# A change to a kernel

A Trainium2 kernel in raw Bass. Each change is traced through the code before it is run; then its result is given, and at the end why.

## The inputs

From the reference program:

~~~python
D_MODEL = 1024
BATCH = 1
SEQ = 256
DEPTH = 1
N_MIXERS = 4
MIX_WIDTH = D_MODEL // 4
HEAD_DIM = 64
N_HEADS = MIX_WIDTH // HEAD_DIM
CHUNK = 64
ROPE_THETA = 10000.0
NORM_EPS = 1e-6
NEG_INF = -1e30
CONV_W = 4
NSA_KV_GROUPS = 2
NSA_HPG = N_HEADS // NSA_KV_GROUPS
KV_WIDTH = NSA_KV_GROUPS * HEAD_DIM
CMP_LEN = 32
CMP_STRIDE = 16
SEL_BLOCK = 64
SEL_TOPK = 16
WINDOW = 512
WIN_QBLOCK = 128
SEL_QBLOCK = 32
FORCE_BONUS = 1e3
PEER_HEADS = 8
PEER_NKEYS = 128
PEER_EXPERTS = PEER_NKEYS * PEER_NKEYS
PEER_QDIM = 256
PEER_TOPK = 16
PEER_TCHUNK = 128
IN_WIDTHS = (
    MIX_WIDTH, MIX_WIDTH, MIX_WIDTH, MIX_WIDTH,
    MIX_WIDTH, MIX_WIDTH, MIX_WIDTH, N_HEADS, N_HEADS, MIX_WIDTH,
    MIX_WIDTH, KV_WIDTH, KV_WIDTH, KV_WIDTH, KV_WIDTH, KV_WIDTH, KV_WIDTH, 3 * N_HEADS,
    MIX_WIDTH, MIX_WIDTH, MIX_WIDTH, MIX_WIDTH,
)
IN_OFFSETS = tuple(int(v) for v in np.cumsum(IN_WIDTHS)[:-1])
N_IN = sum(IN_WIDTHS)
~~~

The reference program's inputs, by name, type and shape:

~~~text
x: float32 [1, 256, 1024]
norm1_g: float32 [1, 1024]
w_in: float32 [1, 1024, 4116]
hgrn_lb: float32 [1, 256]
hgrn_onorm_g: float32 [1, 256]
mlstm_conv_w: float32 [1, 4, 512]
mlstm_conv_b: float32 [1, 512]
mlstm_gate_b: float32 [1, 8]
mlstm_onorm_g: float32 [1, 256]
nsa_qnorm_g: float32 [1, 64]
nsa_knorm_g: float32 [1, 3, 64]
nsa_cmp_pe: float32 [1, 2, 32, 64]
nsa_cmp_w: float32 [1, 2, 2048, 64]
ret_onorm_g: float32 [1, 256]
w_up: float32 [1, 4, 256, 1024]
w_gate: float32 [1, 4, 1024, 1024]
w_out: float32 [1, 1024, 1024]
norm2_g: float32 [1, 1024]
peer_wq: float32 [1, 1024, 2048]
peer_keys: float32 [1, 8, 2, 128, 128]
peer_u: float32 [1, 16384, 1024]
peer_v: float32 [1, 16384, 1024]
~~~

## The kernel

This version passes the check below. Parts that the changes do not touch are left out, as marked.

~~~python
from contextlib import ExitStack
import concourse.bass as bass
from concourse import mybir
F32 = mybir.dt.float32
BF16 = mybir.dt.bfloat16
U32 = mybir.dt.uint32
ALU = mybir.AluOpType
ACT = mybir.ActivationFunctionType
AX = mybir.AxisListType.X
P = 128
T = 256
NT = T // P
D = 1024
KD = D // P
H = 4
HD = 64
NCMP = 15
CMPL = 32
CMPS = 16
CMPR = 3 * 16 + NCMP
PH = 8
PK = 16
NK = 128
# ... lines 24 to 27 left out
UNIT = 2048
WSLOTS = 3
GROUP = 2
NG = NK // GROUP
URING = 4
TB = 8
NJ = NK // 2
# ... lines 35 to 41 left out
RET, HG, ML, NSA = 3, 0, 1, 2
# ... lines 43 to 51 left out
OUT_UNIT = UP_UNIT + 4
WQ_UNIT = OUT_UNIT + 4
# ... lines 54 to 59 left out
AV = {n: i for i, n in enumerate(["hg", "ret", "ml", "cmp", "sel", "win"])}
def offsets(table):
    out, at = {}, 0
# ... lines 63 to 66 left out
def bcast(ap, n):
    return ap.unsqueeze(ap.ndim).to_broadcast([*ap.shape, n])
def repeat(ap, n, axis=1):
    shape = [*ap.shape]
    shape.insert(axis, n)
    return ap.unsqueeze(axis).to_broadcast(shape)
def build(nc, x, w_in, w_cmp, w_gate, w_up, w_out, wq, keys, u_tab, v_tab, g2, late, front, params, out):
# ... lines 74 to 76 left out
    with ExitStack() as ctx:
        def sem(name):
            return ctx.enter_context(nc.semaphore(name))
        TOP = 53200
        arena = ctx.enter_context(nc.sbuf_tensor("arena", [P, TOP], F32))
        ps = ctx.enter_context(nc.psum_tensor("ps", [P, 8, 512], F32))
# ... lines 83 to 85 left out
            def take(self, n):
                a = self.at
                self.at += n
                assert self.at <= self.end, (self.at, self.end)
                return arena[:, a:a + n]
        hbuf = arena[:, 0:NK * T].rearrange("p (j t) -> p j t", t=T)
        peer = Region(NK * T, TOP)
        uring = peer.take(URING * GROUP * D).rearrange("p (s j n) -> p s j n", s=URING, j=GROUP)
        whi = peer.take(GROUP * D).bitcast(BF16).rearrange("p (s j n) -> p s j n", s=2, j=GROUP)
        wlo = peer.take(GROUP * D).bitcast(BF16).rearrange("p (s j n) -> p s j n", s=2, j=GROUP)
        xhi = peer.take(D).bitcast(BF16).rearrange("p (k t) -> p k t", k=KD)
        xlo = peer.take(D).bitcast(BF16).rearrange("p (k t) -> p k t", k=KD)
        ahi = xhi.rearrange("p k t -> p (k t)")[:, 0:2 * GROUP * T].rearrange("p (s j t) -> p s j t", s=2, j=GROUP)
# ... lines 99 to 106 stand in the diff
        g2_sb = peer.take(KD)
        rt = Region(16384, 32768)
        qT = arena[:, 12288:16384].rearrange("p (c t) -> p c t", t=T)
        xn2T = rt.take(KD * T).rearrange("p (k t) -> p k t", k=KD)
# ... lines 111 to 122 left out
        zs = rt.take(32)
# ... lines 124 to 134 left out
        front_sb = fr.take(n_front)
        par_sb = fr.take(n_par)
# ... lines 137 to 147 left out
        small = fr.take(512)
        def const(name):
            o, n = (off_late if name in off_late else off_front)[name]
            return (late_sb if name in off_late else front_sb)[:, o:o + n]
        def par(name):
            o, n = off_par[name]
            return par_sb[:, o:o + n]
        ident = const("ident")
        xs1 = arena[:, 5 * UNIT:6 * UNIT].rearrange("p (a n) -> p a n", a=NT)
        xs2 = rt_big.rearrange("p (a n) -> p a n", a=NT)
# ... lines 158 to 168 left out
        kcp = [fm_h.rearrange("p w n -> p (w n)"), hgr[:, 7168:8192]]
        wcmp = hgr[:, 3072:7168].rearrange("p (l n) -> p l n", l=CMPL)
        cmpx = bufA[0:CMPR, 0:2 * HD]
# ... lines 172 to 190 left out
        kcs = small[0:NCMP, 128:384].rearrange("p (w n) -> p w n", w=2)
        cmpS = sqb[:, 0:128]
        cmpT = sqb[:, 128:256]
        kcn = bufA[0:NCMP, 1024:1280]
        kcT = bufA[:, 1280:1312]
        pcT = bufB[0:NCMP, 0:1024]
        wslot = lambda n: wring[:, n % WSLOTS, :]
        wpart = lambda m, w: wparts[:, SPLIT.index(m) % WSLOTS, w, :]
        unit_size = lambda m: KD * 48 if m == SMALL else UNIT
        def head_norm(o):
# ... lines 201 to 207 stand in the diff
        rms_ready, root_ready, xs_ready = sem("rms_ready"), sem("root_ready"), sem("xs_ready")
        xt_full, xn_ready = sem("xt_full"), sem("xn_ready")
        proj_full, proj_done = sem("proj_full"), sem("proj_done")
        hg_logs, hg_sigs, hg_q_ready = sem("hg_logs"), sem("hg_sigs"), sem("hg_q_ready")
        hg_d_ready, hg_e_ready = sem("hg_d_ready"), sem("hg_e_ready")
        hg_qe_ready, hg_ke_ready = sem("hg_qe_ready"), sem("hg_ke_ready")
        hg_full, hg_copied = sem("hg_full"), sem("hg_copied")
        qk_ms_ready, qk_root = sem("qk_ms_ready"), sem("qk_root")
        qk_normed, rope_pool, roped, kdup_ready, qn_ready = (sem("qk_normed"), sem("rope_pool"), sem("roped"),
                                                             sem("kdup_ready"), sem("qn_ready"))
        tr_full, tr_taken = sem("tr_full"), sem("tr_taken")
        av_full, av_taken = sem("av_full"), sem("av_taken")
        o_square, o_ms, o_root, o_ready = sem("o_square"), sem("o_ms"), sem("o_root"), sem("o_ready")
        ret_full, ret_a_ready = sem("ret_full"), sem("ret_a_ready")
        conv_done, conv_sig, conv_ready = sem("conv_done"), sem("conv_sig"), sem("conv_ready")
        ml_f, ml_logs, ml_rows = sem("ml_f"), sem("ml_logs"), sem("ml_rows")
        ml_bc_full, ml_d_ready, ml_e_ready, ml_full, ml_w_ready = (
            sem("ml_bc_full"), sem("ml_d_ready"), sem("ml_e_ready"), sem("ml_full"), sem("ml_w_ready"))
        sig_ready, gate_ready = sem("sig_ready"), sem("gate_ready")
        kcp_ready, cmp_full, cmp_out, kc_ms, kc_root, kc_ready = (
            sem("kcp_ready"), sem("cmp_full"), sem("cmp_out"), sem("kc_ms"), sem("kc_root"), sem("kc_ready"))
        cs_full, cs_ready, ce_ready, pc_ready = sem("cs_full"), sem("cs_ready"), sem("ce_ready"), sem("pc_ready")
        att_full, att_max, att_exp = sem("att_full"), sem("att_max"), sem("att_exp")
        up_full, up_mul, up_add = sem("up_full"), sem("up_mul"), sem("up_add")
        y_full, y_taken = sem("y_full"), sem("y_taken")
        xhi_ready, xlo_ready = sem("xhi_ready"), sem("xlo_ready")
        whi_ready, wlo_ready = sem("whi_ready"), sem("wlo_ready")
        cmp_loaded, cmp_copied, cmp_sorted = sem("cmp_loaded"), sem("cmp_copied"), sem("cmp_sorted")
        q_full, q_done, s_full, s_done = sem("q_full"), sem("q_done"), sem("s_full"), sem("s_done")
        vals_ready, g_exp, routed = sem("vals_ready"), sem("g_exp"), sem("routed")
        hi_ready, lo_first, lo_ready = sem("hi_ready"), sem("lo_first"), sem("lo_ready")
        ahi_ready, alo_ready = sem("ahi_ready"), sem("alo_ready")
        group_full, gelu_done = sem("group_full"), sem("gelu_done")
        oh_ready, g_full, g_taken, y2_full, y2_ready = (sem("oh_ready"), sem("g_full"), sem("g_taken"),
                                                        sem("y2_full"), sem("y2_ready"))
# ... lines 243 to 252 left out
            else:
                eng.wait_ge(lo_ready, n - 2 * GROUP)
# ... lines 255 to 263 stand in the diff
                        sp.wait_ge(*stream[n - WSLOTS][1])
                    else:
# ... lines 266 to 271 stand in the diff
                if n == WQ_UNIT + 1:
                    sp.wait_ge(up_add, 12)
                    sp.wait_ge(up_mul, 16)
                    for s in range(URING):
                        sp.dma_start(uring[:, s], u_tab[s].rearrange("p (j n) -> p j n", j=GROUP)
                                     ).then_inc(u_loaded[s], 16)
            sp.wait_ge(*stream[N_UNITS - WSLOTS][1])
            sp.dma_start(wslot(N_UNITS), keys).then_inc(w_loaded[N_UNITS % WSLOTS], 16)
            for a in range(NT):
                sp.wait_ge(y2_ready, a + 1)
                sp.dma_start(out[a * P:(a + 1) * P, :], xres[:, a, :]).then_inc(stored, 16)
            sp.wait_ge(stored, 16 * NT)
        @block.tensor
# ... lines 285 to 293 stand in the diff
            def mm3(o, sta, mov, start, stop):
                mm(o, sta[0], mov[0], start=start, stop=False)
                mm(o, sta[0], mov[1], start=False, stop=False)
                return mm(o, sta[1], mov[0], start=False, stop=stop)
# ... lines 298 to 310 stand in the diff
                        else:
                            last = mm(o, w[:, k, c], x[:, k, :], start=(k == 0), stop=(k == KD - 1))
                return last
            def token_tiles(bank, m, x):
                w = wslot(m).rearrange("p (k n) -> p k n", k=KD) if m not in SPLIT else parts(m)
# ... lines 316 to 329 left out
            def proj(u):
                wait_unit(u)
                if u >= 2:
                    pe.wait_ge(proj_done, u - 1)
                b = u % 2
                x = xn_parts if u in SPLIT else xn1
                if u == SMALL:
                    w = wslot(u)[:, 0:unit_size(u)].rearrange("p (k n) -> p k n", k=KD)
                    for k in range(KD):
                        mm(ps[0:36, b, 0:T], w[:, k, 0:36], x[:, k, :], start=(k == 0), stop=(k == KD - 1))
                    for a in range(NT):
                        for k in range(KD):
# ... lines 342 to 348 stand in the diff
            def gate(i):
                u = N_PROJ + i
                wait_low(pe, u)
                pe.wait_ge(proj_done, u - 1)
                feature_tiles(u % 2, u, xn_parts).then_inc(proj_full, 1)
            def hg_level(li):
                if li == 0:
                    pe.wait_ge(hg_sigs, 1)
                    pe.wait_ge(hg_q_ready, 1)
                    q, k = hg_q, hg_k
                else:
                    pe.wait_ge(hg_qe_ready, li)
                    pe.wait_ge(hg_ke_ready, li)
                    q, k = hg_qe[:, li % 2, :], hg_ke[:, li % 2, :]
                if li >= 2:
                    pe.wait_ge(hg_copied, li - 1)
                b = 2 + 2 * (li % 2)
                for f in range(2):
                    for par_ in range(2):
                        r = slice(64 * par_, 64 * par_ + 64)
                        if LEVELS[li] == 128:
                            last = mm(ps[:, b + par_, f * P:(f + 1) * P], k[r, f * T:f * T + P],
                                      q[r, f * T + P:f * T + T], start=True, stop=True)
                            continue
                        for st in range(2):
                            c = f * T + st * P
                            last = mm(ps[:, b + par_, c:c + P], k[r, c:c + P], q[r, c:c + P],
                                      start=True, stop=True)
                last.then_inc(hg_full, 1)
            def av(name, weights, values, blocks=None):
                n = AV[name]
                if n >= 1:
                    pe.wait_ge(av_taken, n)
# ... lines 382 to 423 left out
            def att_av(name, n, a, taken):
                pe.wait_ge(tr_taken, taken)
                if a == 0:
                    pe.wait_ge(av_taken, AV[name])
                p = att_p[n % 2].rearrange("p (s h n) -> p s h n", s=2, h=H)
                c0 = 512 if name == "sel" else 640
                for h in range(H):
                    g = c0 - 0 + (h // 2) * HD
                    for s in range(a + 1):
                        last = mm(ps[:, 7, a * 256 + h * HD:a * 256 + (h + 1) * HD], p[:, s, h, :],
                                  tmv[:, s, g:g + HD], start=(s == 0), stop=(s == a))
                if a == 1:
                    last.then_inc(av_full, 1)
# ... lines 437 to 447 stand in the diff
            proj(8), hg_level(6)
            proj(9), proj(10)
            hg_level(7), hg_level(8)
            proj(11)
# ... lines 452 to 481 left out
            proj(14), proj(15), proj(16)
            pe.wait_ge(conv_ready, 1)
            pe.wait_ge(ml_d_ready, 1)
# ... lines 485 to 496 stand in the diff
                for h in range(H):
                    for s in range(a + 1):
# ... lines 499 to 520 stand in the diff
                    f, r = h // 2, slice(64 * (h % 2), 64 * (h % 2) + 64)
                    last = mm(ps[:, 4 + h % 2, a * 32 + f * 16:a * 32 + f * 16 + NCMP],
# ... lines 523 to 529 stand in the diff
                for h in range(H):
                    c = (a * H + h) * 16
                    last = tp(ps[0:NCMP, 6, h * P:(h + 1) * P], cmpT[:, c:c + NCMP], ident)
# ... lines 533 to 539 stand in the diff
                for h in range(H):
                    last = mm(ps[:, 7, a * 256 + h * HD:a * 256 + (h + 1) * HD],
                              pcT[:, (a * H + h) * P:(a * H + h + 1) * P],
# ... lines 543 to 571 stand in the diff
                w = wslot(UP_UNIT + i).rearrange("p (k n) -> p k n", k=2)
                for c in range(4):
# ... lines 574 to 589 left out
            for q in range(4):
                wait_unit(OUT_UNIT + q)
                if q == 0:
                    pe.wait_ge(up_add, 12)
# ... lines 594 to 607 stand in the diff
            for u in range(8):
                a, c4 = u // 4, u % 4
# ... lines 610 to 616 left out
            def u_group(s, g, gelus=True):
                if gelus:
                    pe.wait_ge(gelu_done, g - 1)
                for j in range(GROUP):
                    columns_low(pe, g * GROUP + j + 1)
                    for k in range(KD):
                        o = ps[:, s % 2, j * T:(j + 1) * T]
                        h_, l_ = whi[:, s % 2, j, k * P:(k + 1) * P], wlo[:, s % 2, j, k * P:(k + 1) * P]
                        mm(o, h_, xhi[:, k, :], start=(k == 0), stop=False)
                        mm(o, h_, xlo[:, k, :], start=False, stop=False)
                        last = mm(o, l_, xhi[:, k, :], start=False, stop=(k == KD - 1))
                last.then_inc(group_full, 1)
            def spread(s, n):
# ... lines 630 to 641 stand in the diff
            tr_begin("i")
            for w in range(2):
                for a in range(NT):
                    last = tp(ps[:, 6, w * T + a * P:w * T + (a + 1) * P], picked[:, w, a, :], ident)
            last.then_inc(tr_full, 1)
            tr_begin("g")
# ... lines 648 to 653 stand in the diff
                    u_group(s, i * 4 + s)
            def v_group(s, g, first=False, final=False):
                pe.wait_ge(alo_ready, g + 1)
                b = s % 2
                for j in range(GROUP):
                    columns_low(pe, g * GROUP + NK + j + 1)
                    for a in range(NT):
                        ah, al = ahi[:, b, j, a * P:(a + 1) * P], alo[:, b, j, a * P:(a + 1) * P]
                        st, en = first and j == 0, final and j == GROUP - 1
# ... lines 663 to 682 left out
        def _(act):
            act_fn = nc.scalar.activation
            count = [0]
            def link(ins):
                count[0] += 1
                ins.then_inc(act_done, 1)
                act.wait_ge(act_done, count[0])
            def signal(ins, s, value):
                ins.then_inc(s, 1)
                act.wait_ge(s, value)
            def w_high(m):
# ... lines 694 to 700 left out
                act_fn(wpart(m, 0), wslot(m), ACT.Copy).then_inc(whi_ready, 1)
            def x_high(n, dst, src):
                for i in range(2):
                    act.wait_ge(xn_ready, 2 * n + i + 1)
                    act_fn(dst[:, 4 * i:4 * i + 4, :], src[:, 4 * i:4 * i + 4, :], ACT.Copy
                           ).then_inc(xhi_ready, 1)
            def evacuate(u):
# ... lines 708 to 710 left out
                if u in (0, 1):
                    dst, src = fm_h[:, u, :], b
                elif u in (2, 3, 4, 5):
                    dst, src = tm[:, :, (u - 2) * 256:(u - 1) * 256], by_token
                elif u in (6, 7):
                    dst, src = fm_m[:, 2 * (u - 6):2 * (u - 6) + 2, :].rearrange("p f t -> p (f t)"), b
                elif u == 8:
                    dst, src = fm_c.rearrange("p w t -> p (w t)"), b
                elif u == SMALL:
                    act_fn(rows[0:4, 3, :], b[0:4, 0:T], ACT.Copy)
                    act_fn(rows[0:4, 4, :], b[32:36, 0:T], ACT.Copy)
                    dst, src = tmg[:, :, 768:780], b[:, T:T + 24].rearrange("p (a n) -> p a n", a=NT)
                elif u in (10, 11, 12, 13):
                    dst, src = tmv[:, :, (u - 10) * 256:(u - 9) * 256], by_token
                elif u in (14, 15, 16):
                    dst, src = tmg[:, :, (u - 14) * 256:(u - 13) * 256], by_token
# ... lines 727 to 729 left out
            def gate(i):
                u = N_PROJ + i
                act.wait_ge(proj_full, u + 1)
                m, k = ORDER[i // 4], 2 * (i % 4)
                signal(act_fn(gates[:, m, k:k + 2, :].rearrange("p k t -> p (k t)"), ps[:, u % 2, :],
                              ACT.Sigmoid), proj_done, u + 1)
                if u + WSLOTS in SPLIT:
                    w_high(u + WSLOTS)
            def hg_exp(li):
# ... lines 739 to 743 left out
                L = LEVELS[li]
# ... lines 745 to 767 left out
            def root(ready, at, dst, src, s):
                act.wait_ge(ready, at)
                signal(act_fn(dst, src, ACT.Sqrt), s, at)
# ... lines 771 to 790 left out
            act.wait_ge(av_full, AV["hg"] + 1)
# ... lines 792 to 796 left out
            act.wait_ge(av_full, AV["ret"] + 1)
# ... lines 798 to 807 left out
            signal(act_fn(bufB, bufB, ACT.Exp), ml_e_ready, 1)
            signal(act_fn(sgb.rearrange("p a n -> p (a n)"), tmg.rearrange("p a n -> p (a n)"), ACT.Sigmoid),
# ... lines 810 to 828 stand in the diff
                take_turned(f"pc{a}", pcT[:, a * 512:(a + 1) * 512], ps[0:NCMP, 6, :])
            def att_exps(n, a):
# ... lines 831 to 835 left out
                                  accum_out=zsum[:, 1 + n // 2, a * H + h:a * H + h + 1])
                signal(last, att_exp, n + 1)
# ... lines 838 to 865 stand in the diff
            def high(s, at):
                act.wait_ge(u_loaded[s % 4], at)
                for j in range(GROUP):
                    act_fn(whi[:, s % 2, j], uring[:, s % 4, j], ACT.Copy).then_inc(hi_ready, 1)
            high(0, 16)
            high(1, 16)
            for u in range(8):
                act.wait_ge(q_full, u + 1)
                act_fn(qT[:, 2 * u:2 * u + 2, :].rearrange("p c t -> p (c t)"), ps[:, u % 2, :], ACT.Copy
                       ).then_inc(q_done, 1)
            for u in range(8):
                act.wait_ge(s_full, u + 1)
                act_fn(s_sb[:, u // 4, 4 * (u % 4):4 * (u % 4) + 4, :].rearrange("p c n -> p (c n)"),
                       ps[:, 2 + u % 4, :], ACT.Copy).then_inc(s_done, 1)
# ... lines 880 to 882 left out
            def u_step(i, s, table=u_tab, skip=0):
                g = i * 4 + s
                act.wait_ge(group_full, g + 1)
                act_fn(hbuf[:, bass.ds(g * GROUP, GROUP), :].rearrange("p j t -> p (j t)"), ps[:, s % 2, :],
                       ACT.Gelu).then_inc(gelu_done, 1)
                high(s + 2, i * 16 + (16 if s < 2 else 32))
                columns_low(act, g * GROUP + 2 * GROUP)
                reload(table, g + 1 + URING - skip, (s + 1) % URING)
            columns_low(act, GROUP)
# ... lines 892 to 903 stand in the diff
                    u_step(i, s)
            for g in range(NG - 8, NG):
                late_ = g + 1 + URING >= NG
                u_step(g // 4, g % 4, v_tab if late_ else u_tab, NG if late_ else 0)
# ... lines 908 to 914 left out
            def v_step(i, s, loads=True):
                g = i * 4 + s
                act.wait_ge(group_full, g + NG + 1)
# ... lines 918 to 935 left out
        def _(dve):
            v = nc.vector
            count = [0]
            def link(ins):
                count[0] += 1
                ins.then_inc(dve_done, 1)
                dve.wait_ge(dve_done, count[0])
            def signal(ins, s, value):
# ... lines 944 to 952 stand in the diff
                link(v.reciprocal(st[:, 6:8], st[:, 4:6]))
                for a in range(NT):
                    signal(v.tensor_scalar(xs[:, a, :], xres[:, a, :], st[:, 6 + a:7 + a], None, ALU.mult),
                           xs_ready, 2 * n + a + 1)
# ... lines 957 to 961 left out
                for i in range(2):
                    dve.wait_ge(xhi_ready, 2 * n + i + 1)
                    c = slice(4 * i, 4 * i + 4)
                    signal(v.tensor_tensor(low[:, c, :], dst[:, c, :], high[:, c, :], ALU.subtract),
                           xlo_ready, 2 * n + i + 1)
# ... lines 967 to 975 stand in the diff
                c = slice(f * T, (f + 1) * T)
                link(v.tensor_tensor_scan(hg_bc[:, c], const("reset"), hg_d[:, 0, c], 0.0, ALU.mult, ALU.add))
            link(v.tensor_tensor(hg_tot, hg_bc[:, 63::256], hg_bc[:, 127::256], ALU.add))
# ... lines 979 to 981 left out
            def hg_diff(li):
                if li >= 3:
                    dve.wait_ge(hg_e_ready, li - 2)
                L = LEVELS[li]
# ... lines 986 to 989 left out
                if L < 64:
                    ins = v.tensor_tensor(d4, b4, mid.to_broadcast([P, n, 2, L]), ALU.subtract)
                else:
                    ins = v.tensor_tensor(d4[:, :, 0, :], b4[:, :, 0, :],
# ... lines 994 to 1003 left out
            def hg_copy(li):
                dve.wait_ge(hg_full, li + 1)
                b = 2 + 2 * (li % 2)
                if LEVELS[li] == 128:
                    ins = v.tensor_copy(hg_off.rearrange("p (r n) -> p r n", r=2), ps[:, b:b + 2, 0:256])
                else:
                    mask = repeat(const("level")[:, li * P:(li + 1) * P].bitcast(U32), 4)
                    for r in range(2):
                        ins = v.copy_predicated(hg_a[:, 512 * r:512 * (r + 1)].rearrange("p (c n) -> p c n", c=4),
# ... lines 1013 to 1061 left out
            for f in range(4):
                link(v.tensor_scalar(cv[:, f, :], fm_m[:, f, :], cw[:, 4 * f + 3:4 * f + 4], cb[:, f:f + 1],
                                     ALU.mult, ALU.add))
                for back in range(1, 4):
                    ins = v.scalar_tensor_tensor(cv[:, f, back:T], fm_m[:, f, 0:T - back],
# ... lines 1067 to 1071 left out
            def out_norm(n, src, dst, gain):
# ... lines 1073 to 1076 left out
                ins = v.tensor_tensor(head_norm(dst), head_norm(src), bcast(r8, HD), ALU.mult)
# ... lines 1078 to 1093 left out
            for h in range(H):
# ... lines 1095 to 1097 left out
                ins = v.tensor_scalar(mlW[:, h, T:T + P], ps[:, 2 + h // 2, c + P:c + T],
# ... lines 1099 to 1112 left out
            gated(RET, 512, 1)
            gated(HG, 0, 2)
            dve.wait_ge(cmp_out, 1)
            kr = small[0:NCMP, 450:452]
# ... lines 1117 to 1122 stand in the diff
            link(v.scalar_tensor_tensor(den, den, -1.0, den, ALU.mult, ALU.max))
            link(v.tensor_tensor(den, den, enm, ALU.max))
            link(v.reciprocal(den, den))
            dve.wait_ge(av_full, AV["ml"] + 1)
            signal(v.tensor_tensor(head_norm(obuf[:, ML, :]), head_norm(ps[:, 7, :]), bcast(den, HD), ALU.mult),
                   av_taken, 3)
# ... lines 1129 to 1142 stand in the diff
            neg = const("cmpneg").rearrange("p (a n) -> p a n", a=NT)
            for a in range(NT):
# ... lines 1145 to 1159 left out
            def att_mask(n, a):
# ... lines 1161 to 1165 left out
                for r in range(2):
                    src = ps[:, b + r, :].rearrange("p (f n) -> p f n", f=2)
# ... lines 1168 to 1175 left out
            def weigh(i, name, first):
# ... lines 1177 to 1180 left out
                dve.wait_ge(av_full, AV[name] + 1)
# ... lines 1182 to 1196 left out
            for u in range(16):
# ... lines 1198 to 1200 left out
                if u < 4:
                    dst = merged[:, k:k + 2, :].rearrange("p k t -> p (k t)")
                else:
                    if u >= 7:
                        dve.wait_ge(up_add, u - 6)
                    dst = mtmp[:, u % 3, :]
                signal(v.tensor_tensor(dst, ps[:, u % 2, :], g, ALU.mult), up_mul, u + 1)
            for u in range(4):
                dve.wait_ge(y_full, u + 1)
                c = slice(u * 256, (u + 1) * 256)
# ... lines 1211 to 1216 stand in the diff
                dve.wait_ge(hi_ready, n + 1)
                v.tensor_tensor(wlo[:, s, j], uring[:, s, j], whi[:, s, j], ALU.subtract).then_inc(lo_first, 1)
            link(v.tensor_copy(iota_bf, const("iota")))
            def top16(values, index, src, tmp):
# ... lines 1221 to 1258 left out
            link(v.tensor_reduce(z16, v3, AX, ALU.add))
            link(v.reciprocal(z16, z16))
            signal(v.tensor_tensor(v3, v3, bcast(z16, PK), ALU.mult), routed, 1)
            dve.wait_ge(tr_full, TR["i"] + 1)
# ... lines 1263 to 1279 stand in the diff
                v.tensor_tensor(h_, h_, ps[:, 6 + s, :].rearrange("p (t j) -> p j t", t=TB), ALU.mult
                                ).then_inc(g_taken, 1)
            one_hots(0, 0, 0)
            dve.wait_ge(gelu_done, NG // 2)
# ... lines 1284 to 1299 left out
            def v_step(i, s, spreads=False):
# ... lines 1301 to 1304 left out
                dve.wait_ge(group_full, g + NG + 1)
                a_low(s, g + 2)
            dve.wait_ge(gelu_done, NG)
# ... lines 1308 to 1318 left out
            dve.wait_ge(group_full, 2 * NG)
            for a in range(NT):
                v.tensor_tensor(xres[:, a, :].rearrange("p (c n) -> p c n", c=2),
                                xres[:, a, :].rearrange("p (c n) -> p c n", c=2),
                                ps[:, 2 + 2 * a:4 + 2 * a, :], ALU.add).then_inc(y2_ready, 1)
        @block.gpsimd
        def _(pool):
# ... lines 1326 to 1339 left out
            for a in range(NT):
                g.tensor_copy(kdup[:, a], repeat(tmh[:, a, 12:16, :], 2, axis=2)).then_inc(kdup_ready, 1)
# ... lines 1342 to 1348 stand in the diff
                done += 1
                ins.then_inc(kcp_ready, 1)
# ... lines 1351 to 1364 left out
            for u in range(4, 16):
# ... lines 1366 to 1370 left out
                g.tensor_tensor(o, o, mtmp[:, u % 3, :], ALU.add).then_inc(up_add, 1)
            def low(s, at, hi_at):
                pool.wait_ge(u_loaded[s % 4], at)
# ... lines 1374 to 1386 left out
def kernel(x, norm1_g, w_in, hgrn_lb, hgrn_onorm_g, mlstm_conv_w, mlstm_conv_b, mlstm_gate_b,
# ... lines 1388 to 1399 left out
    col, at = {}, 0
# ... lines 1401 to 1480 left out
    arrays = dict(x=a_x, w_in=a_in, w_cmp=np.ascontiguousarray(a_cmp), w_gate=a_gate,
                  w_up=a_up, w_out=a_out, wq=a_wq, keys=a_keys, u_tab=a_u, v_tab=a_v, g2=a_g2,
                  late=a_late, front=a_front, params=a_par)
# ... lines 1484 to 1490 left out
~~~

## The check

Each version is built for the chip and then run in the instruction-level simulator with its race detector on. The run must end, and the outputs must be finite and agree with the reference within bounds. A version can fail by a data race, a semaphore race, a deadlock, NaN or inf, wrong values, a read of memory that it has not written, or a refusal by the build. The simulator fills memory that was never written with NaN and refuses most reads of bytes that still belong to an earlier tile.

## Change 1, to the kernel above

~~~diff
--- before.py
+++ after.py
@@ -99,8 +99,8 @@
         alo = xlo.rearrange("p k t -> p (k t)")[:, 0:2 * GROUP * T].rearrange("p (s j t) -> p s j t", s=2, j=GROUP)
         i1T, i2T, ghT, glT = (peer.take(T) for _ in range(4))
         iota_bf = peer.take(64).bitcast(BF16)
-        oh1h, oh1l, oh2 = (peer.take(TB * n).bitcast(BF16).rearrange("p (s t n) -> p s t n", s=2, t=TB)
-                           for n in (NK, NK, NJ))
+        oh1, oh2h, oh2l = (peer.take(TB * n).bitcast(BF16).rearrange("p (s t n) -> p s t n", s=2, t=TB)
+                           for n in (NK, NJ, NJ))
         top = peer.at
         xres = peer.take(NT * D).rearrange("p (a n) -> p a n", a=NT)
         late_sb = peer.take(n_late)
@@ -201,7 +201,9 @@
             return o.rearrange("p (g n) -> p g n", n=HD)
         def scored(ap4):
             return ps[:, 2:6, 0:384]
-        x_loaded, consts_loaded, stored = sem("x_loaded"), sem("consts_loaded"), sem("stored")
+        x_loaded, stored = [sem(f"x_loaded{a}") for a in range(NT)], sem("stored")
+        late_loaded, front_loaded, params_loaded, g2_loaded = (sem("late_loaded"), sem("front_loaded"),
+                                                               sem("params_loaded"), sem("g2_loaded"))
         w_loaded = [sem(f"w_loaded{i}") for i in range(WSLOTS)]
         u_loaded = [sem(f"u_loaded{i}") for i in range(URING)]
         dve_done, act_done, pool_done = sem("dve_done"), sem("act_done"), sem("pool_done")
@@ -255,9 +257,10 @@
         block = ctx.enter_context(nc.Block())
         @block.sync
         def _(sp):
-            sp.dma_start(xres, x).then_inc(x_loaded, 16)
-            for dst, src in ((late_sb, late), (front_sb, front), (par_sb, params), (g2_sb, g2)):
-                sp.dma_start(dst, src).then_inc(consts_loaded, 16)
+            for a in range(NT):
+                sp.dma_start(xres[:, a, :], x[:, a, :]).then_inc(x_loaded[a], 16)
+            sp.dma_start(late_sb, late).then_inc(late_loaded, 16)
+            sp.dma_start(par_sb, params).then_inc(params_loaded, 16)
             for n, (src, _) in enumerate(stream):
                 if n >= WSLOTS:
                     if n - WSLOTS not in SPLIT:
@@ -266,6 +269,9 @@
                         wait_low(sp, n - WSLOTS)
                 z = unit_size(n)
                 sp.dma_start(wslot(n)[:, 0:z], src[:, 0:z]).then_inc(w_loaded[n % WSLOTS], 16)
+                if n == 0:
+                    sp.dma_start(front_sb, front).then_inc(front_loaded, 16)
+                    sp.dma_start(g2_sb, g2).then_inc(g2_loaded, 16)
                 if n == N_PROJ:
                     sp.wait_ge(av_full, AV["hg"] + 1)
                     sp.dma_start(wcmp.rearrange("p l n -> p (l n)"), w_cmp).then_inc(cmp_loaded, 16)
@@ -285,9 +291,9 @@
         def _(pe):
             mm, tp = nc.tensor.matmul, nc.tensor.transpose
             def turn_x(src, ready_at):
-                pe.wait_ge(xs_ready, ready_at)
-                for k in range(KD):
-                    for a in range(NT):
+                for a in range(NT):
+                    pe.wait_ge(xs_ready, ready_at + a)
+                    for k in range(KD):
                         last = tp(ps[:, 2 + k // 2, (k % 2) * T + a * P:(k % 2) * T + (a + 1) * P],
                                   src[:, a, k * P:(k + 1) * P], ident)
                 last.then_inc(xt_full, 1)
@@ -298,13 +304,13 @@
             def parts(m):
                 return [wpart(m, w).rearrange("p (k n) -> p k n", k=KD) for w in range(2)]
             xn_parts = [xnp[:, 0], xnp[:, 1]]
-            def feature_tiles(bank, m, x, halves=False):
+            def feature_tiles(bank, m, x, halves=None):
                 w = wslot(m).rearrange("p (k n) -> p k n", k=KD) if m not in SPLIT else parts(m)
                 for i in range(2):
                     for k in range(KD):
                         o, c = ps[:, bank, i * T:(i + 1) * T], slice(i * P, (i + 1) * P)
-                        if halves and i == 0 and k % 4 == 0:
-                            pe.wait_ge(xn_ready, k // 4 + 1)
+                        if halves is not None and i == 0 and k % 4 == 0:
+                            pe.wait_ge(xn_ready, halves + k // 4 + 1)
                         if m in SPLIT:
                             last = mm3(o, [q[:, k, c] for q in w], [q[:, k, :] for q in x],
                                        start=(k == 0), stop=(k == KD - 1))
@@ -342,7 +348,7 @@
                             last = mm(ps[:, b, T + 12 * a:T + 12 * a + 12], x[:, k, a * P:(a + 1) * P],
                                       w[:, k, 36:48], start=(k == 0), stop=(k == KD - 1))
                 elif u in FEATURES:
-                    last = feature_tiles(b, u, x, halves=(u == 0))
+                    last = feature_tiles(b, u, x, halves=0 if u == 0 else None)
                 else:
                     last = token_tiles(b, u, x)
                 last.then_inc(proj_full, 1)
@@ -437,11 +443,12 @@
             def turn_out(name, m, ready_at):
                 pe.wait_ge(o_ready, ready_at)
                 turn_heads(name, lambda f, a: obuf[:, m, a * 256 + f * P:a * 256 + (f + 1) * P])
-            pe.wait_ge(consts_loaded, 64)
-            turn_x(xs1, 2)
+            pe.wait_ge(late_loaded, 16)
+            turn_x(xs1, 1)
             proj(0), proj(1), proj(2), proj(3)
-            hg_level(0), hg_level(1)
-            proj(4), hg_level(2)
+            hg_level(0)
+            proj(4)
+            hg_level(1), hg_level(2)
             proj(5), hg_level(3)
             proj(6), hg_level(4)
             proj(7), hg_level(5)
@@ -485,12 +492,21 @@
             full_scores(cv[:, 0:2], cv[:, 2:4], ml_full)
             pe.wait_ge(cmp_loaded, 16)
             pe.wait_ge(kcp_ready, 12)
-            pe.wait_ge(ml_w_ready, 1)
+            pe.wait_ge(av_taken, AV["ret"] + 1)
             for l in range(CMPL):
                 at = l if l < CMPS else l % CMPS + CMPS
-                last = mm(ps[0:CMPR, 2, 0:2 * HD], kcp[l // CMPS][:, at:at + CMPS * (CMPR - 1) + 1:CMPS],
+                last = mm(ps[0:CMPR, 7, 0:2 * HD], kcp[l // CMPS][:, at:at + CMPS * (CMPR - 1) + 1:CMPS],
                           wcmp[:, l, :], start=(l == 0), stop=(l == CMPL - 1))
             last.then_inc(cmp_full, 1)
+            gate(0)
+            pe.wait_ge(cmp_copied, 1)
+            for w in range(2):
+                for g in range(2):
+                    c = T // CMPS * (2 * w + g)
+                    last = mm(ps[0:NCMP, 7, 256 + (2 * w + g) * HD:256 + (2 * w + g + 1) * HD], ident[0:CMPR, c:c + NCMP],
+                              cmpx[:, w * HD:(w + 1) * HD], start=True, stop=True)
+            last.then_inc(cmp_sorted, 1)
+            pe.wait_ge(ml_w_ready, 1)
             tr_begin("mlden")
             ones = const("ones")
             for a in range(NT):
@@ -499,22 +515,16 @@
                         last = mm(ps[:, 6, 4 * a + h:4 * a + h + 1], tri(mlW)(a, s, h), ones[:, 0:1],
                                   start=(s == 0), stop=(s == a))
             last.then_inc(tr_full, 1)
-            pe.wait_ge(cmp_copied, 1)
-            for w in range(2):
-                for g in range(2):
-                    c = T // CMPS * (2 * w + g)
-                    last = mm(ps[0:NCMP, 3, (2 * w + g) * HD:(2 * w + g + 1) * HD], ident[0:CMPR, c:c + NCMP],
-                              cmpx[:, w * HD:(w + 1) * HD], start=True, stop=True)
-            last.then_inc(cmp_sorted, 1)
+            pe.wait_ge(cmp_out, 1)
             av("ml", tri(mlW), lambda s, h: tmv[:, s, 768 + h * HD:768 + (h + 1) * HD])
-            gate(0), gate(1)
+            gate(1), gate(2)
             pe.wait_ge(kc_ready, 1)
             tr_begin("kcmp")
             for g in range(2):
                 last = tp(ps[:, 6, g * 16:g * 16 + NCMP],
                           kcn.rearrange("p (g n) -> p g n", g=2)[:, g, :], ident[0:NCMP, 0:NCMP])
             last.then_inc(tr_full, 1)
-            gate(2)
+            gate(3)
             pe.wait_ge(tr_taken, TR["kcmp"] + 1)
             for a in range(NT):
                 for h in range(H):
@@ -523,7 +533,7 @@
                               attT[r, 3, f, a * P:(a + 1) * P], kcT[r, f * 16:f * 16 + NCMP],
                               start=True, stop=True)
             last.then_inc(cs_full, 1)
-            gate(3)
+            gate(4)
             pe.wait_ge(pc_ready, 1)
             for a in range(NT):
                 tr_begin(f"pc{a}")
@@ -533,7 +543,7 @@
                 last.then_inc(tr_full, 1)
             pe.wait_ge(cs_ready, 1)
             att_scores(0, 0, 0)
-            gate(4)
+            gate(5)
             pe.wait_ge(tr_taken, TR["pc1"] + 1)
             pe.wait_ge(av_taken, AV["cmp"])
             for a in range(NT):
@@ -543,29 +553,29 @@
                               kcs[:, 1, (h // 2) * HD:(h // 2 + 1) * HD], start=True, stop=True)
             last.then_inc(av_full, 1)
             att_scores(1, 0, 1)
-            gate(5)
+            gate(6)
             att_turn(0, 0, ["s0"])
-            gate(6)
+            gate(7)
             att_turn(1, 1, ["s1a", "s1b"])
             att_av("sel", 0, 0, TR["s0"] + 1)
             att_scores(2, 1, 0)
-            gate(7)
+            gate(8)
             att_av("sel", 1, 1, TR["s1b"] + 1)
-            gate(8)
+            gate(9)
             turn_out("o3", RET, 1)
+            gate(10)
             turn_out("o0", HG, 2)
-            gate(9)
             att_scores(3, 1, 1)
-            gate(10)
+            gate(11)
             turn_out("o1", ML, 3)
-            gate(11)
+            gate(12)
             att_turn(2, 0, ["w0"])
-            gate(12)
+            gate(13)
             att_turn(3, 1, ["w1a", "w1b"])
             att_av("win", 2, 0, TR["w0"] + 1)
-            gate(13)
+            gate(14)
             att_av("win", 3, 1, TR["w1b"] + 1)
-            gate(14), gate(15)
+            gate(15)
             def ups(i):
                 m = ORDER[i]
                 wait_unit(UP_UNIT + i)
@@ -594,14 +604,13 @@
                 if q >= 2:
                     pe.wait_ge(y_taken, q - 1)
                 token_tiles(q % 2, OUT_UNIT + q, merged).then_inc(y_full, 1)
-            turn_x(xs2, 4)
-            pe.wait_ge(xn_ready, 4)
+            turn_x(xs2, 3)
             pe.wait_ge(y_taken, 4)
             for u in range(8):
                 wait_unit(WQ_UNIT + u)
                 if u >= 2:
                     pe.wait_ge(q_done, u - 1)
-                feature_tiles(u % 2, WQ_UNIT + u, xn2T).then_inc(q_full, 1)
+                feature_tiles(u % 2, WQ_UNIT + u, xn2T, halves=2 if u == 0 else None).then_inc(q_full, 1)
             wait_unit(N_UNITS)
             pe.wait_ge(q_done, 8)
             kk = wslot(N_UNITS).rearrange("p (c n) -> p c n", c=16)
@@ -630,12 +639,12 @@
                 pe.wait_ge(oh_ready, n + 1)
                 for t in range(TB):
                     o = ps[:, 6 + s % 2, t * NJ:(t + 1) * NJ]
-                    mm(o, oh1h[:, s % 2, t, :], oh2[:, s % 2, t, :], start=True, stop=False)
-                    last = mm(o, oh1l[:, s % 2, t, :], oh2[:, s % 2, t, :], start=False, stop=True)
+                    mm(o, oh1[:, s % 2, t, :], oh2h[:, s % 2, t, :], start=True, stop=False)
+                    last = mm(o, oh1[:, s % 2, t, :], oh2l[:, s % 2, t, :], start=False, stop=True)
                 last.then_inc(g_full, 1)
             for s in range(4):
                 u_group(s, s, gelus=s >= 2)
-            with pe.Fori(1, NG // 8) as i:
+            with pe.Fori(1, NG // 8 - 1) as i:
                 for s in range(4):
                     u_group(s, i * 4 + s)
             pe.wait_ge(routed, 1)
@@ -648,6 +657,8 @@
             for a in range(NT):
                 last = tp(ps[:, 6, a * P:(a + 1) * P], vals[:, a].rearrange("p c k -> p (c k)"), ident)
             last.then_inc(tr_full, 1)
+            for s in range(4):
+                u_group(s, NG // 2 - 4 + s)
             with pe.Fori(NG // 8, NG // 4) as i:
                 for s in range(4):
                     spread(s, i * 4 + s - NS)
@@ -810,19 +821,20 @@
                    sig_ready, 1)
             w_high(19)
             act.wait_ge(cmp_full, 1)
-            signal(act_fn(cmpx, ps[0:CMPR, 2, 0:2 * HD], ACT.Copy), cmp_copied, 1)
+            signal(act_fn(cmpx, ps[0:CMPR, 7, 0:2 * HD], ACT.Copy), cmp_copied, 1)
+            gate(0)
             act.wait_ge(cmp_sorted, 1)
-            signal(act_fn(kcs.rearrange("p w n -> p (w n)"), ps[0:NCMP, 3, 0:4 * HD], ACT.Copy), cmp_out, 1)
-            gate(0), gate(1)
+            signal(act_fn(kcs.rearrange("p w n -> p (w n)"), ps[0:NCMP, 7, 256:256 + 4 * HD], ACT.Copy), cmp_out, 1)
+            root(kc_ms, 1, small[0:NCMP, 450:452], small[0:NCMP, 450:452], kc_root)
+            gate(1), gate(2)
             act.wait_ge(av_taken, AV["ml"] + 1)
             signal(act_fn(sqb, obuf[:, ML, :], ACT.Square), o_square, 3)
             root(o_ms, 3, r8, r8, o_root)
-            root(kc_ms, 1, small[0:NCMP, 450:452], small[0:NCMP, 450:452], kc_root)
             act.wait_ge(tr_full, TR["kcmp"] + 1)
             signal(act_fn(kcT[:, 0:32].rearrange("p (g n) -> p g n", g=2)[:, :, 0:NCMP],
                           ps[:, 6, 0:32].rearrange("p (g n) -> p g n", g=2)[:, :, 0:NCMP], ACT.Copy),
                    tr_taken, TR["kcmp"] + 1)
-            gate(2), gate(3)
+            gate(3), gate(4)
             act.wait_ge(cs_ready, 1)
             signal(act_fn(cmpT, cmpS, ACT.Exp), ce_ready, 1)
             for a in range(NT):
@@ -838,28 +850,30 @@
             def att_take(n, names):
                 for s, name in enumerate(names):
                     take_turned(name, att_p[n % 2][:, s * 512:(s + 1) * 512])
-            gate(4)
+            gate(5)
             att_exps(0, 0)
-            gate(5)
+            gate(6)
             att_take(0, ["s0"])
             att_exps(1, 1)
-            gate(6)
+            gate(7)
             att_take(1, ["s1a", "s1b"])
-            gate(7)
+            gate(8)
             att_exps(2, 0)
-            gate(8)
+            gate(9)
             def take_out(name, m):
                 take_turned(name, outsT[:, m].rearrange("p f t -> p (f t)"))
-            take_out("o3", RET), take_out("o0", HG)
-            gate(9), gate(10)
+            take_out("o3", RET)
+            gate(10)
+            take_out("o0", HG)
+            gate(11)
             take_out("o1", ML)
             att_exps(3, 1)
-            gate(11)
+            gate(12)
             act.wait_ge(av_full, AV["sel"] + 1)
             att_take(2, ["w0"])
-            gate(12)
+            gate(13)
             att_take(3, ["w1a", "w1b"])
-            gate(13), gate(14), gate(15)
+            gate(14), gate(15)
             take_out("o2", NSA)
             root(rms_ready, 2, zs[:, 4:6], zs[:, 2:4], root_ready)
             x_high(1, xhi, xn2T)
@@ -892,12 +906,15 @@
             reload(u_tab, URING, 0)
             for s in range(4):
                 u_step(0, s)
-            with act.Fori(1, NG // 8) as i:
+            with act.Fori(1, NG // 8 - 2) as i:
                 for s in range(4):
                     u_step(i, s)
             act.wait_ge(vals_ready, 1)
             signal(act_fn(vals.rearrange("p a c k -> p (a c k)"), vals.rearrange("p a c k -> p (a c k)"),
                           ACT.Exp), g_exp, 1)
+            with act.Fori(NG // 8 - 2, NG // 8) as i:
+                for s in range(4):
+                    u_step(i, s)
             act.wait_ge(tr_taken, TR["g"] + 1)
             with act.Fori(NG // 8, NG // 4 - 2) as i:
                 for s in range(4):
@@ -944,9 +961,15 @@
                 ins.then_inc(s, 1)
                 dve.wait_ge(s, value)
             def rms(n, xs, st, g, dst, high, low):
-                for a in range(NT):
-                    link(v.tensor_tensor_reduce(xs[:, a, :], xres[:, a, :], xres[:, a, :], 1.0, 0.0, ALU.mult,
-                                                ALU.add, st[:, a:a + 1]))
+                if n == 0:
+                    for a in range(NT):
+                        dve.wait_ge(x_loaded[a], 16)
+                        link(v.tensor_tensor_reduce(xs[:, a, :], xres[:, a, :], xres[:, a, :], 1.0, 0.0, ALU.mult,
+                                                    ALU.add, st[:, a:a + 1]))
+                    dve.wait_ge(params_loaded, 16)
+                else:
+                    link(v.tensor_reduce(st[:, 0:2], st[:, 24:32].rearrange("p (a q) -> p a q", a=NT), AX, ALU.add))
+                    dve.wait_ge(g2_loaded, 16)
                 signal(v.tensor_scalar(st[:, 2:4], st[:, 0:2], 1.0 / D, EPS, ALU.mult, ALU.add),
                        rms_ready, n + 1)
                 dve.wait_ge(root_ready, n + 1)
@@ -967,9 +990,8 @@
             def mean_squares(dst, src, n):
                 link(v.tensor_reduce(dst, src, AX, ALU.add))
                 return v.tensor_scalar(dst, dst, 1.0 / HD, EPS, ALU.mult, ALU.add)
-            dve.wait_ge(x_loaded, 16)
-            dve.wait_ge(consts_loaded, 64)
             rms(0, xs1, small, par("g1"), xn1, xnp[:, 0], xnp[:, 1])
+            dve.wait_ge(front_loaded, 16)
             dve.wait_ge(hg_logs, 1)
             link(v.scalar_tensor_tensor(hg_d[:, 0, :], fm_h[:, 0, :], 0.0, hg_t, ALU.min, ALU.subtract))
             for f in range(2):
@@ -1117,6 +1139,14 @@
             ksq = sqb[0:NCMP, 0:128]
             link(v.tensor_tensor(ksq, kcs[:, 0, :], kcs[:, 0, :], ALU.mult))
             signal(mean_squares(kr, ksq.rearrange("p (g n) -> p g n", n=HD), 2), kc_ms, 1)
+            dve.wait_ge(kc_root, 1)
+            link(v.reciprocal(kr, kr))
+            kv3 = kcs[:, 0, :].rearrange("p (g n) -> p g n", g=2)
+            link(v.tensor_tensor(kv3, kv3, bcast(kr, HD), ALU.mult))
+            k4 = kcn.rearrange("p (g r n) -> p g r n", g=2, r=2)
+            signal(v.tensor_tensor(k4, repeat(kv3, 2, axis=2),
+                                   repeat(par("gkc")[0:NCMP].rearrange("p (g n) -> p g n", g=2), 2, axis=2),
+                                   ALU.mult), kc_ready, 1)
             dve.wait_ge(tr_full, TR["mlden"] + 1)
             den = small[:, 48:56]
             signal(v.tensor_copy(den, ps[:, 6, 0:8]), tr_taken, TR["mlden"] + 1)
@@ -1129,14 +1159,6 @@
             link(out_norm(3, obuf[:, ML, :], obuf[:, ML, :], None))
             gain(obuf[:, ML, :], par("gm"))
             gated(ML, 256, 3)
-            dve.wait_ge(kc_root, 1)
-            link(v.reciprocal(kr, kr))
-            kv3 = kcs[:, 0, :].rearrange("p (g n) -> p g n", g=2)
-            link(v.tensor_tensor(kv3, kv3, bcast(kr, HD), ALU.mult))
-            k4 = kcn.rearrange("p (g r n) -> p g r n", g=2, r=2)
-            signal(v.tensor_tensor(k4, repeat(kv3, 2, axis=2),
-                                   repeat(par("gkc")[0:NCMP].rearrange("p (g n) -> p g n", g=2), 2, axis=2),
-                                   ALU.mult), kc_ready, 1)
             dve.wait_ge(cs_full, 1)
             s4 = cmpS.rearrange("p (a h n) -> p a h n", a=NT, h=H)
             link(v.memset(cmpS, NEG))
@@ -1211,6 +1233,9 @@
                 signal(v.tensor_tensor(xres[:, :, c], xres[:, :, c],
                                        ps[:, u % 2, :].rearrange("p (a n) -> p a n", a=NT), ALU.add),
                        y_taken, u + 1)
+                for a in range(NT):
+                    link(v.tensor_tensor_reduce(xs2[:, a, c], xres[:, a, c], xres[:, a, c], 1.0, 0.0, ALU.mult,
+                                                ALU.add, zs[:, 24 + 4 * a + u:25 + 4 * a + u]))
             rms(1, xs2, zs, g2_sb, xn2T, xhi, xlo)
             for n in range(2 * GROUP):
                 s, j = n // GROUP, n % GROUP
@@ -1263,17 +1288,19 @@
             link(v.tensor_copy(i1T, ps[:, 6, 0:T]))
             signal(v.tensor_copy(i2T, ps[:, 6, T:2 * T]), tr_taken, TR["i"] + 1)
             dve.wait_ge(tr_full, TR["g"] + 1)
-            rounded = oh2[:, 0].rearrange("p t n -> p (t n)")[:, 0:T]
+            rounded = oh1[:, 0].rearrange("p t n -> p (t n)")[:, 0:T]
             link(v.tensor_copy(rounded, ps[:, 6, 0:T]))
             link(v.tensor_copy(ghT, rounded))
             signal(v.tensor_tensor(glT, ps[:, 6, 0:T], ghT, ALU.subtract), tr_taken, TR["g"] + 1)
             def one_hots(s, n, half):
+                v.tensor_tensor(oh1[:, s], repeat(const("iota"), TB), bcast(i1T[:, bass.ds(n * TB, TB)], NK),
+                                ALU.is_equal)
+                j = iota_bf[:, half * NJ:(half + 1) * NJ]
                 for t in range(TB):
                     c = bass.ds(n * TB + t, 1)
-                    v.tensor_scalar(oh1h[:, s, t, :], iota_bf, i1T[:, c], ghT[:, c], ALU.is_equal, ALU.mult)
-                    v.tensor_scalar(oh1l[:, s, t, :], iota_bf, i1T[:, c], glT[:, c], ALU.is_equal, ALU.mult)
-                v.tensor_tensor(oh2[:, s], repeat(const("iota")[:, half * NJ:(half + 1) * NJ], TB),
-                                bcast(i2T[:, bass.ds(n * TB, TB)], NJ), ALU.is_equal).then_inc(oh_ready, 1)
+                    v.tensor_scalar(oh2h[:, s, t, :], j, i2T[:, c], ghT[:, c], ALU.is_equal, ALU.mult)
+                    ins = v.tensor_scalar(oh2l[:, s, t, :], j, i2T[:, c], glT[:, c], ALU.is_equal, ALU.mult)
+                ins.then_inc(oh_ready, 1)
             def times_g(s, n, half):
                 dve.wait_ge(g_full, n + half * NS + 1)
                 h_ = hbuf[:, half * NJ:(half + 1) * NJ, bass.ds(n * TB, TB)]
@@ -1342,7 +1369,7 @@
             w_low(12), w_low(13)
             pool.wait_ge(av_full, AV["hg"] + 1)
             pool.wait_ge(proj_done, 9)
-            pool.wait_ge(consts_loaded, 64)
+            pool.wait_ge(params_loaded, 16)
             done = 0
             def one_by_one(ins):
                 nonlocal done
~~~

### Trace

1. Hunks in order.
- One-hot tiles become `oh1` (NK wide) and `oh2h`, `oh2l` (NJ wide), bf16.
- Semaphores: `x_loaded[a]`, and one each for late, front, params and g2. SP issues x by halves, then late and params, then unit 0, front, g2.
- `turn_x` loops a outside k; `feature_tiles` takes an `xn_ready` offset.
- `hg_level(1)` moves behind `proj(4)`.
- Compressed keys move from banks 2 and 3 to bank 7; `ml_w_ready` is waited for later; gates shift by one place on PE and ACT.
- The up-phase loops split on PE and ACT.
- `rms` for n=1 sums squares piecewise into `zs[:, 24:32]` and `xs2`.
- The kc block moves earlier on DVE; Pool waits for `params_loaded`.

2. One-hot space and shapes. `oh1` takes 8*128 = 1024 fp32 words, which is 2048 bf16 = 2*8*128. Each `oh2` takes 512 words, which is 1024 bf16 = 2*8*64. The total is 2048 words against 2560 before. The gate moves from the i1 side to the i2 side; the product over the contracted partitions is still [i1 matches][i2 matches](gh+gl). The slice of `iota_bf` for half 1 is 64..127, as before for `const("iota")`. `rounded` lies in `oh1[:, 0]`, 1024 elements, 256 used; its reader is linked before `one_hots` rewrites it. `oh_ready` rides on the last DVE write, and VectorE's queue is strict FIFO by the Trainium skill's PSUM page. Closed.

3. Loads. Does PE use a constant that has not landed? `turn_x` needs only `ident`. It is also used for the `picked` transposes late in the kernel, and PE now waits for `late_loaded`; the `off_late` contents are left out, so that name's placement is inferred from that use. DVE waits for each `x_loaded[a]`, then `params_loaded` before `par("g1")`, then `front_loaded` before `const("reset")`. ACT and Pool inherit params through `rms_ready` and their own wait. Each semaphore has one DMA of 16, so no partial counts mix. `g2_loaded` is waited for in `rms(1)`.

4. `turn_x`. First call: a=0 waits for 1, a=1 for 2. Second call: 3 and 4. DVE signals `2*n+a+1`, which is 1,2 and 3,4. Banks 2 to 5 are filled before one `xt_full`. Second `feature_tiles`: k=0 waits for xn_ready 2+0+1=3, k=4 for 4. Both match x_high's `2*n+i+1`.

5. Hgrn order. `proj(4)` waits for `proj_done` 3 and its weights only, and no printed line makes these depend on `hg_level(1)`. `hg_level(2)` still follows `hg_copied` 1. No cycle appears.

6. Bank 7. The last old reader of bank 7 is DVE's take of the ret heads; `pe.wait_ge(av_taken, AV["ret"] + 1)` is 2, so it is done. PE writes columns 0:128, ACT copies them and raises `cmp_copied`; PE waits for that before writing 256:512. ACT reads 256+4*64=512, the bank's end. PE waits for `cmp_out` before `av("ml")` writes bank 7. Two engines never share the bank unordered.

7. Does dropping `ml_w_ready` in front of the cmp matmuls expose an SBUF target? `cmpx` and `kcn` lie in `bufA`. If `mlW` were in `bufA`, the old code's `cmpx` copy, which came after `ml_w_ready` and before `av("ml")`, would already have spoiled it; the in-place Exp on `bufB` fits `mlW` in `bufB`. So neither `cmpx` nor the earlier `kcn` touches `mlW`. `kcs` is in `small[128:384]`; whether an ml scalar sits there is in lines left out. PE's last read of `bufA` by the ret product, if it is there, precedes `av_taken` 2.

8. kc chain. DVE raises `kc_ms` and waits for `kc_root`. ACT runs `root(kc_ms...)` right after `cmp_out`, before gates 1 and 2, so no ACT wait on later DVE work comes between. `ksq` in `sqb` is read before DVE reaches `av_taken` ml, and ACT's Square into `sqb` waits for that. Closed.

9. Gates for a deadlock. Gate i on PE needs gate i-2 evacuated. PE: 0, sorted, ml, 1, 2, kcmp, 3, cs, 4, pc, scores 0, 5, ... ACT: 0, cmp_sorted, 1, 2, kcmp, 3, 4, cs_ready, pc, 5, exps 0, 6, take s0. Gate 4 on PE needs gate 2, which ACT does before kcmp. PE's `tr_taken` pc1 comes after its gate 5 issue, and ACT takes pc before gate 5. Later: PE 9, o3, 10, o0, scores 3, 11, o1, 12, w0, 13, w1, 14, 15; ACT 9, o3, 10, o0, 11, o1, exps 3, 12, w0, 13, w1, 14, 15. Orders agree and the turn names keep their order.

10. Up loops. NG=64. PE does groups 0..3, 4..27, then `routed`, transposes, 28..31, then 32 on. ACT does 0..3, 4..23, then `vals_ready` and Exp, then 24..31. PE group 27 waits for `gelu_done` 26, that is ACT groups up to 25, which follow `vals_ready` from DVE. DVE's `vals_ready` comes before its `routed`, and PE's early groups ask nothing of `routed`. `routed` needs `g_exp`, issued before ACT group 24. No cycle. Groups 24..31 of `hbuf` cover columns 12288..16384, the `qT` range, already consumed; `vals` lies above only where groups 32 on write, after `tr_taken` "g".

11. `rms(1)`. After each y chunk, `signal` waits for the `xres` add; the squares go to `xs2[:, a, c]` and sums to `zs` columns 24..31, one each: a=0,u=0 is 24, a=1,u=3 is 31, the last of `zs`' 32. `tensor_reduce` gives `st[:, 0:2]`, with links. Question: does `xs2` (`rt_big`) or `zs` overlay something still read at u=0? PE is still reading `merged` for q=1..3 then, whereas before DVE wrote there only after `y_taken` 4. The placements of `merged` and `rt_big` are in left-out lines; `rt` and the front tiles may share columns. The printed lines show no overlap, so this stays open without a failure.

12. Weighing. Every count, wait and bank in printed lines closes. The riskiest new access is the early write of `xs2` and `zs` during the output projection; for the bank move, `pe.wait_ge(cmp_out, 1)` closes it. If the early write overlaid `merged`, a data race would come first. The forecast is a pass, with that reserve.

Verdict before the run: it passes the check (chance of passing: 73 in 100).

### Result

The version passed the check.

## Why change 1 passed

A near version failed with a semaphore race:

~~~text
SemaphoreRace: DVE (I-4998) waits for semaphore $100 x_loaded >= 16, which can be met by SP (I-52) (incremented it to 16) and also by SP (I-53) (incremented it to 32): on hardware the wait may pass after either.
~~~

From that version to this one (the hunks that bear on the fault; 3 others are left out):

~~~diff
--- before.py
+++ after.py
@@ -202,5 +202,5 @@
         def scored(ap4):
             return ps[:, 2:6, 0:384]
-        x_loaded, stored = sem("x_loaded"), sem("stored")
+        x_loaded, stored = [sem(f"x_loaded{a}") for a in range(NT)], sem("stored")
         late_loaded, front_loaded, params_loaded, g2_loaded = (sem("late_loaded"), sem("front_loaded"),
                                                                sem("params_loaded"), sem("g2_loaded"))
@@ -259,5 +259,5 @@
         def _(sp):
             for a in range(NT):
-                sp.dma_start(xres[:, a, :], x[:, a, :]).then_inc(x_loaded, 16)
+                sp.dma_start(xres[:, a, :], x[:, a, :]).then_inc(x_loaded[a], 16)
             sp.dma_start(late_sb, late).then_inc(late_loaded, 16)
             sp.dma_start(par_sb, params).then_inc(params_loaded, 16)
@@ -964,5 +964,5 @@
                 if n == 0:
                     for a in range(NT):
-                        dve.wait_ge(x_loaded, 16 * (a + 1))
+                        dve.wait_ge(x_loaded[a], 16)
                         link(v.tensor_tensor_reduce(xs[:, a, :], xres[:, a, :], xres[:, a, :], 1.0, 0.0, ALU.mult,
                                                     ALU.add, st[:, a:a + 1]))
~~~

The place most likely to break is the split load of `x`. SP now issues two DMAs, one per half, and DVE starts squaring half 0 while half 1 may still be in flight. The near version counted both on one semaphore and waited for `16 * (a + 1)`. Its message says that the wait `x_loaded >= 16` can be met by SP (I-52), which took it to 16, and also by SP (I-53), which took it to 32.

The rule is in the DMA skill page as well: up to 16 engines post their increments independently, so two DMAs in flight on one semaphore can reach 16 before the first has fully landed. The page asks for one semaphore per in-flight slot. The simulator's message and the page agree.

In the passing version `x_loaded` is a list. `sp.dma_start(xres[:, a, :], x[:, a, :]).then_inc(x_loaded[a], 16)` is the only increment of each entry, and `dve.wait_ge(x_loaded[a], 16)` can be met only by that DMA's full count. The same change gives late, params, front and g2 a semaphore each. The old kernel shared `consts_loaded` among four DMAs, but every printed wait was for the full 64, and `x_loaded` had a single DMA, so no wait there fell between two increments.

The trace in hindsight. The forecast was right. Step 3 decided it: "Each semaphore has one DMA of 16, so no partial counts mix" is the point at which the near version failed.

Step 7 rested on left-out lines for the places of `mlW` and the ml scalars in `small`, step 3 for `off_late`, and step 11 for `merged` and `rt_big`. The run met no race or wrong value there, which settles the doubts about `bufA`, `small[128:384]` and the early `xs2` writes for the simulator. The chip was not run.

To carry over. When one DMA is split into several that are in flight together and a consumer waits for the first part alone, check that each part increments its own semaphore, since a threshold below the full total of their shared count does not say which DMA landed.
